# A change to a kernel

A Trainium2 kernel in raw Bass. Each change is traced through the code before it is run; then its result is given, and at the end why.

## The inputs

From the reference program:

~~~python
D_MODEL = 1024
BATCH = 1
SEQ = 2048
DEPTH = 1
D_MIX = D_MODEL
D_RG = D_MIX // 2
D_ML = D_MIX - D_RG
RG_BLOCKS = 8
RG_BLOCK_DIM = D_RG // RG_BLOCKS
RG_C = 8.0
ML_HEADS = 4
ML_HEAD_DIM = D_ML // ML_HEADS
ML_CHUNK = 64
CONV_WIDTH = 4
D_FF = 4 * D_MODEL
EPS = 1e-6
SPLIT_SIZES = (D_RG, D_RG, D_ML, D_ML, D_ML, D_ML, ML_HEADS, ML_HEADS)
D_IN = sum(SPLIT_SIZES)
kernel_name = "hymba_rglru_mlstm_sandwich_layer"
_drawn_inputs = setup_inputs
def setup_inputs(seed: int = 0) -> dict:
    key = jax.random.key(seed)
    ks = jax.random.split(key, 24)
    f32 = jnp.float32
    nrm = lambda k, shape, scale: jax.random.normal(k, shape, f32) * scale
    gain = lambda k, shape: 1.0 + 0.02 * jax.random.normal(k, shape, f32)
    u = jax.random.uniform(ks[9], (DEPTH, D_RG), f32, 0.9, 0.999)
    p = u ** (1.0 / RG_C)
    rg_lambda = jnp.log(p) - jnp.log1p(-p)
    ml_fgate_b = jnp.linspace(3.0, 6.0, ML_HEADS, dtype=f32)[None, :] + nrm(ks[13], (DEPTH, ML_HEADS), 0.1)
    return {
        "x": jax.random.normal(ks[0], (BATCH, SEQ, D_MODEL), f32),
        "pre_mix_gain": gain(ks[1], (DEPTH, D_MODEL)),
        "w_in": nrm(ks[2], (DEPTH, D_MODEL, D_IN), D_MODEL ** -0.5),
        "rg_conv_w": nrm(ks[3], (DEPTH, CONV_WIDTH, D_RG), CONV_WIDTH ** -0.5),
        "rg_conv_b": nrm(ks[4], (DEPTH, D_RG), 0.02),
        "rg_gate_r_w": nrm(ks[5], (DEPTH, RG_BLOCKS, RG_BLOCK_DIM, RG_BLOCK_DIM), RG_BLOCK_DIM ** -0.5),
        "rg_gate_r_b": nrm(ks[6], (DEPTH, D_RG), 0.02),
        "rg_gate_i_w": nrm(ks[7], (DEPTH, RG_BLOCKS, RG_BLOCK_DIM, RG_BLOCK_DIM), RG_BLOCK_DIM ** -0.5),
        "rg_gate_i_b": nrm(ks[8], (DEPTH, D_RG), 0.02),
        "rg_lambda": rg_lambda,
        "ml_conv_w": nrm(ks[10], (DEPTH, CONV_WIDTH, 2 * D_ML), CONV_WIDTH ** -0.5),
        "ml_conv_b": nrm(ks[11], (DEPTH, 2 * D_ML), 0.02),
        "ml_igate_b": nrm(ks[12], (DEPTH, ML_HEADS), 0.1),
        "ml_fgate_b": ml_fgate_b,
        "rg_out_gain": gain(ks[14], (DEPTH, D_RG)),
        "ml_out_gain": gain(ks[15], (DEPTH, D_ML)),
        "w_out": nrm(ks[16], (DEPTH, D_MIX, D_MODEL), D_MIX ** -0.5),
        "post_mix_gain": gain(ks[17], (DEPTH, D_MODEL)),
        "pre_mlp_gain": gain(ks[18], (DEPTH, D_MODEL)),
        "mlp_w_up": nrm(ks[19], (DEPTH, D_MODEL, D_FF), D_MODEL ** -0.5),
        "mlp_w_down": nrm(ks[20], (DEPTH, D_FF, D_MODEL), D_FF ** -0.5),
        "post_mlp_gain": gain(ks[21], (DEPTH, D_MODEL)),
    }
def setup_inputs(seed=0):
    import zlib
    import numpy as np
    out = dict(_drawn_inputs(seed))
    spreads = {}
    factors = {'rg_gate_r_b': 8.0,
     'rg_gate_i_b': 8.0,
     'ml_conv_b': 6.159,
     'ml_igate_b': 200.0,
     'rg_out_gain': 94.843,
     'ml_out_gain': 83.651,
     'post_mix_gain': 10.297,
     'pre_mlp_gain': 41.835,
     'post_mlp_gain': 55.589}
    for name, (base, spread) in spreads.items():
        noise = np.random.default_rng([zlib.crc32(name.encode()), seed]).standard_normal(out[name].shape)
        drawn = base * np.exp(spread * noise) if base else spread * noise
        out[name] = __import__('jax').numpy.asarray(drawn.astype(out[name].dtype))
    for name, factor in factors.items():
        out[name] = (out[name] * factor).astype(out[name].dtype)
    return out
~~~

## The kernel

This version passes the check below. Parts that the changes do not touch are left out, as marked.

~~~python
import math
from contextlib import ExitStack
import concourse.bass as bass
from concourse import mybir
F32 = mybir.dt.float32
F32R = mybir.dt.float32r
ALU = mybir.AluOpType
ACT = mybir.ActivationFunctionType
ds = bass.ds
P = 128
D = 1024
SEQ = 2048
KT = D // P
NG = 4
CHUNK = 128
# ... lines 16 to 18 left out
NC = SEQ // CHUNK
STEPS = NG * NT
DFF = 4096
# ... lines 22 to 46 left out
    def ready(self, step):
        return step + 1 + self.credit
    def freed(self, step):
        return step + 1 + self.base
# ... lines 51 to 67 left out
def build_mixers(nc, a, k, block):
    with ExitStack() as ctx:
# ... lines 70 to 161 left out
        squared, ms_made, std_made, rstd_made, scaled = (sem(n) for n in ("squared", "ms_made", "std_made", "rstd_made",
                                                                         "scaled"))
# ... lines 164 to 626 left out
        def _(act):
            s.give_credit(act, ACT_S)
            def ready(names, step):
                for n in names.split():
                    act.wait_ge(s[n], s.ready(step))
            def freed(names, step):
                for n in names.split():
                    act.wait_ge(s[n], s.freed(step))
            def copy_unit(u, p):
# ... lines 636 to 639 left out
                else:
                    freed({"v": "tr_v", "o": "tr_o", "g": "gg"}[u], p)
                    dst = {"v": v_t, "o": o_t, "g": g_x}[u][:]
# ... lines 643 to 858 left out
        def _(dve):
            s.give_credit(dve, DVE_S)
            dve.sem_inc(c_step, CPT)
            def ready(names, step):
                for n in names.split():
                    dve.wait_ge(s[n], s.ready(step))
            def freed(names, step):
                for n in names.split():
                    dve.wait_ge(s[n], s.freed(step))
# ... lines 868 to 1007 left out
            count = 0
# ... lines 1009 to 1037 left out
            def gate_log1p(p):
                nonlocal count
                dve.wait_ge(z_made, p + 1)
                count = fold_log1p(nc, dve, own, count, r_z[:], r_s[:], r_t[:], r_abs[:])
# ... lines 1042 to 1066 left out
            def decay_rates():
# ... lines 1068 to 1070 left out
                count = fold_log1p(nc, dve, own, count, lam_z[:], lam_s[:], lam_t[:], lam_o[:])
# ... lines 1072 to 1239 left out
class Tally:
    def __init__(self, sem, start):
        self.sem, self.start = sem, start
    def at(self, n):
        return self.sem, n + self.start
PRODUCTS = (("a11", "b11", 0, True), ("s3", "t3", 1, True), ("s2", "t2", 0, False), ("a22", "t4", 1, False),
            ("s1", "t1", 0, False), ("a12", "b21", 2, True), ("s4", "b22", 0, False))
FIRST_SET = (0, 5, 1, 2, 3, 4, 6)
EVERY_SET = tuple(range(7))
def build_output(nc, a, k, out, block):
    NB = 2
    TB = NC // NB
    HALVES = 2
    PAIRS = DFF // (2 * P)
    SETS = NB * PAIRS
# ... lines 1255 to 1258 left out
    with ExitStack() as ctx:
        base = k["u_at"]
        def at(kb, name, shape, dt=F32):
            return nc.alloc_sbuf_tensor_at("o_" + name, shape, dt, offset=base + int(kb * 1024))
# ... lines 1263 to 1272 left out
        def halves_of(tile):
            return [tile[:, 0:2], tile[:, 2:4]]
        def in_w(n):
            return [[t[2 * n + q].rearrange("p (k t) -> p k t", t=512) for q in range(2)] for t in (w_hi, w_lo)]
        form = {"b11": [halves_of(vb_hi[:, 0]), halves_of(vb_lo[:, 0])],
                "b21": [halves_of(vb_hi[:, 1]), halves_of(vb_lo[:, 1])],
                "b22": [halves_of(b22_hi[:]), halves_of(b22_lo[:])],
# ... lines 1280 to 1286 stand in the diff
        slot_lo = {n: at(w_at[n] + 2, n + "_lo", [P, 4, P], F32R) for n in w_at}
        up_raw = [at(116 + 8 * b, f"up_raw{b}", [P, KT, 2 * P]) for b in range(2)]
        sums = {n: at(140 + 2 * i, n + "_sum", [P, 4, P]) for i, n in enumerate(("s3", "s1", "s2", "s4"))}
        stage = [at(8, "stage0", [P, 2, 1024]), at(108, "stage1", [P, 2, 1024])]
        h1_t = [at(96 + 4 * b, f"h1_t{b}", [P, D]) for b in range(2)]
        v_t = at(104, "v_t", [P, D])
# ... lines 1293 to 1301 stand in the diff
        post_mlp = at(104, "post_mlp", [P, D])
        last_junk = at(96, "last_junk", [P, D])
# ... lines 1304 to 1306 left out
        s_rg, s_y = k["mm_rg"], k["mm_ml"]
# ... lines 1308 to 1311 left out
        up_mm, dn_mm = (Tally(x, after_mixers) for x in pe_sems[3:5])
        slot_hi_made, form_hi_made, snap, relu_made, down_hi_made, ff_hi_made = (
            Tally(x, after_mixers) for x in act_sems[8:14])
        sum_made, slot_lo_made, form_lo_made, joined, squared, down_lo_made, ff_lo_made, added = (
# ... lines 1316 to 1322 stand in the diff
        xh_in, xh0 = k["xh_in"], k["xh_in_base"]
        v_out = [Tally(x, k["v_out_base"]) for x in k["v_out"]]
        gains_in, gains0 = k["gains_in"], k["gains_in_base"]
        post_mlp_in = Tally(k["post_mlp_in"], k["post_mlp_in_base"])
        h1_out, rg_scale = [sem(f"h1_out{b}") for b in range(2)], sem("rg_scale")
        out_tiles = out[0].rearrange("(n p) d -> p n d", p=P)
        v_forms = k["v_d"].rearrange("p h (z k) t -> p h z k t", z=2)
        v_slabs = k["v_d"].rearrange("p h (z k) t -> p (h z) k t", z=2)
        parked_form = {"b11": v_forms[:, 0, 0], "b21": v_forms[:, 0, 1], "b22": v_forms[:, 1, 1]}
        parked_form |= {n: k["t_d"][:, i] for i, n in enumerate(("t1", "t3", "t2", "t4"))}
        def order_of(S):
# ... lines 1334 to 1342 stand in the diff
        def set_loops(engine, program):
            for b in range(2):
                program(0, b, 0)
            with engine.Fori(1, PAIRS // 2 - 1) as j:
# ... lines 1347 to 1365 left out
        def is_set(S, n):
            return isinstance(S, int) and S == n
# ... lines 1368 to 1379 left out
        def _(sp):
# ... lines 1381 to 1390 left out
            def park_out(n):
                sp.wait_ge(s["vhi"], s.ready(n))
                half, j = (n - TB) // 4, n % 4
                sp.dma_start(k["v_d"][:, half, :, j * P:(j + 1) * P], park[n % 2][:]).then_inc(v_out[n % 2].sem, 16)
            def load_up(pair, b):
                sp.dma_start(up_raw[b][:], up[:, :, ds(pair * (2 * P), 2 * P)]).then_inc(up_in[b].sem, 16)
            def store_ff(S, b, B):
                sp.wait_ge(*squared.at((S + 1) * 4))
                dst = k["ff_d"][:, ds((S - PAIRS * B) * 2, 2), B * 1024:(B + 1) * 1024]
# ... lines 1400 to 1407 stand in the diff
            def load_down(tile, b):
                sp.dma_start(down_raw[b][:], down[ds(tile * P, P), :]).then_inc(down_in[b].sem, 16)
# ... lines 1410 to 1417 stand in the diff
                        load_up((S + 2) % PAIRS, b)
                else:
                    load_up(S + (2 - PAIRS * B), b)
                if not is_set(S, 0):
# ... lines 1422 to 1427 stand in the diff
                    for i in range(2, 7):
                        load_form(i)
                if is_set(S, SETS - 2):
                    load_down(0, 0)
                    load_down(1, 1)
                if is_set(S, SETS - 1):
                    for p in range(2):
                        sp.wait_ge(*ff_out[p].at(16 * (PAIRS // 2 + 1)))
# ... lines 1436 to 1453 left out
            load_y(TB)
            load_y(TB + 1)
            for n in range(NC):
                if n + 2 < NC:
                    if n >= TB:
                        load_y(n + 2)
# ... lines 1460 to 1466 stand in the diff
            sp.dma_start(post_mlp[:], a["post_mlp_gain"][0].partition_broadcast(P)).then_inc(post_mlp_in.sem, 16)
            for p in range(2):
                sp.wait_ge(*ff_out[p].at(16 * PAIRS))
            chunk_loops(sp, down_chunk)
        @block.gpsimd
        def _(pool):
            def add_final(T):
                pool.wait_ge(s["fm"], s.ready(T))
# ... lines 1475 to 1490 stand in the diff
            for i in range(4):
                pool.dma_start(slab[:], v_slabs[:, :, i, :]).then_inc(slab_in.sem, 16)
                pool.wait_ge(*slab_in.at(16 * (i + 1)))
# ... lines 1494 to 1501 stand in the diff
            for T in range(NC):
                add_final(T)
            pool.wait_ge(*fin_out.at(16 * NC))
        @block.tensor
        def _(pe):
# ... lines 1507 to 1514 left out
            def project(n, part):
                bank, evac, done = ((rg_of(n), "mix_rg", s_rg["mm_rg"]), (ml_ps, "mix", s_y["mm_ml"]))[part]
                ks = range(part * 4, part * 4 + 4)
# ... lines 1518 to 1523 left out
                hi, lo = y_parts(n)
# ... lines 1525 to 1531 left out
            def transposes(n):
# ... lines 1533 to 1536 left out
                if n == TB // 2 + 1 or n == TB:
                    pe.wait_ge(s["vhi"], s.freed(n))
# ... lines 1539 to 1541 left out
                last.then_inc(s["tr"], 1)
            def up_set(j, b, B):
# ... lines 1544 to 1570 stand in the diff
                c = j * 2 + b
                pe.wait_ge(*down_lo_made.at((c + 1) * FC))
# ... lines 1573 to 1593 stand in the diff
        def _(act):
            s.give_credit(act, "mix_rg sq1 std1 sq2 std2 vhi sqf stdf")
            def ready(names, step):
                for n in names.split():
                    act.wait_ge(s[n], s.ready(step))
            def square_sum(src, n, T, junk=junk_ps.rearrange("p h d -> p (h d)")):
                nc.scalar.activation(junk, src, ACT.Square,
                                     accum_out=stat["ss" + n][:, ds(T, 1)]).then_inc(s["sq" + n], 1)
            def root(n, T):
                ready("ms" + n, T)
                nc.scalar.activation(stat["std" + n][:, ds(T, 1)], stat["ms" + n][:, ds(T, 1)], ACT.Sqrt
                                     ).then_inc(s["std" + n], 1)
            def scale_rg(n):
                act.wait_ge(s_rg["mm_rg"], s_rg.ready(n))
                if n == 1:
                    act.wait_ge(*k["y_stored"][0])
                if n > 1:
                    ready("v", n - 2)
                    act.wait_ge(h1_out[n % 2], (n // 2) * 16)
                nc.scalar.activation(h1_t[n % 2][:], rg_of(n).rearrange("p h d -> p (h d)"), ACT.Copy,
                                     scale=stat["s_rg"][:, n:n + 1]).then_inc(s["mix_rg"], 1)
            def copy_out_v(n):
                ready("tr", n)
                src = v_transposed(n)
                if n < TB:
                    half, j = n // 4, n % 4
                    nc.scalar.activation(raw_a[:, half, :, j * P:(j + 1) * P], src[:, 0:4], ACT.Copy)
                    nc.scalar.activation(raw_b[:, half, :, j * P:(j + 1) * P], src[:, 4:8], ACT.Copy
                                         ).then_inc(s["vhi"], 1)
                else:
# ... lines 1624 to 1647 stand in the diff
                    act.wait_ge(*up_in[b].at((j + 1) * 16))
                    src = of_pair(b, name)
                else:
                    act.wait_ge(*sum_made.at(S * 4 + (tuple(sums).index(name) + 1)))
# ... lines 1652 to 1657 stand in the diff
            def snapshot(S, j, b, n):
                p, bank, name = ((0, 0, "c11"), (1, 1, "c22"), (2, 0, "c21"))[n]
                act.wait_ge(*up_mm.at(S * 7 + (place(S, p) + 1)))
                if n == 0:
                    if is_set(S, 0):
                        act.wait_ge(*form_lo_made.at(6))
                    elif is_set(S, 1):
                        act.wait_ge(*v_out[0].at(16 * (TB // 2)))
                        act.wait_ge(*v_out[1].at(16 * (TB // 2)))
                    else:
                        act.wait_ge(*ff_out[b].at(j * 16))
                nc.scalar.activation(output_of(S, b, name), ps[:, set_banks[b][bank], :], ACT.Copy).then_inc(snap.sem, 1)
            def rectify(S, b):
                act.wait_ge(*up_mm.at(S * 7 + 7))
                nc.scalar.activation(output_of(S, b, "c12"), ps[:, set_banks[b][0], :], ACT.Relu).then_inc(relu_made.sem, 1)
            def next_slot(S, j, b, n):
                if isinstance(S, int) and S + 1 >= SETS:
                    return
                p = EVERY_SET[n]
                act.wait_ge(*up_mm.at(S * 7 + (place(S, p) + 1)))
                high_of_slot(S + 1, j + b, 1 - b, n)
            def down_high(c, tile, b):
                act.wait_ge(*down_in[tile % 2].at((c * 2 + (tile // 2 + 1)) * 16))
                nc.scalar.activation(w_hi[b * FC + tile], down_raw[tile % 2][:], ACT.Copy).then_inc(down_hi_made.sem, 1)
            def ff_high(c, tb):
                p = tb % 2
                act.wait_ge(*ff_in[p].at((c * 2 + (tb // 2 + 1)) * 16))
                for i in range(2):
                    nc.scalar.activation(ff_hi[p][:, 2 * i:2 * i + 2], ff_raw[p][:, 2 * i:2 * i + 2], ACT.Copy
# ... lines 1687 to 1758 stand in the diff
                square_sum(h1_t[b][:], "2", n)
# ... lines 1760 to 1766 stand in the diff
            def down_chunk(j, b):
                c = j * 2 + b
                last = isinstance(j, int) and c == CHUNKS - 1
                for tb in range(NT):
                    q = c * NT + tb
                    if not last or tb + 1 < NT:
                        if is_set(q, 0):
                            act.wait_ge(*up_mm.at(SETS * 7))
# ... lines 1775 to 1786 left out
            nc.scalar.activation(stat["s_rg"][:], stat["t_rg"][:], ACT.Sqrt).then_inc(rg_scale, 1)
            act.wait_ge(rg_scale, 3)
            scale_rg(0)
# ... lines 1790 to 1797 stand in the diff
            s.give_credit(dve, "mix ms1 rs1 h1m h1 ms2 rs2 v msf rsf fm")
            def ready(names, step):
                for n in names.split():
                    dve.wait_ge(s[n], s.ready(step))
            def mean(n, T):
                ready("sq" + n, T)
                nc.vector.tensor_scalar(stat["ms" + n][:, ds(T, 1)], stat["ss" + n][:, ds(T, 1)], 1.0 / D, EPS,
                                        ALU.mult, ALU.add).then_inc(s["ms" + n], 1)
# ... lines 1806 to 1809 left out
            def mixed(n):
                dve.wait_ge(gains_in, gains0 + 32)
                ready("mix_rg", n)
                dve.wait_ge(s_y["mm_ml"], s_y.ready(n))
                nc.vector.tensor_tensor(h1_t[n % 2][:], ml_ps.rearrange("p h d -> p (h d)"), h1_t[n % 2][:], ALU.add
                                        ).then_inc(s["mix"], 1)
            def residual_scale(n):
                inverse("1", n)
                ready("rs1", n)
                nc.vector.scalar_tensor_tensor(out=h1_t[n % 2][:], in0=h1_t[n % 2][:], scalar=stat["rs1"][:, n:n + 1],
                                               in1=post_mix[:], op0=ALU.mult, op1=ALU.mult).then_inc(s["h1m"], 1)
            def residual_add(n):
                ready("h1m", n)
                dve.wait_ge(xh_in[n % 2], xh0 + (n // 2 + 1) * 16)
                nc.vector.tensor_tensor(h1_t[n % 2][:], h1_t[n % 2][:], xh[n % 2][:], ALU.add).then_inc(s["h1"], 1)
            def normalised(n):
                inverse("2", n)
                ready("rs2", n)
# ... lines 1828 to 1854 stand in the diff
                dve.wait_ge(*slot_hi_made.at(S * 7 + (n + 1)))
                nc.vector.tensor_tensor(slot_lo[name][:], src, slot_hi[name][:].bitcast(F32), ALU.subtract
                                        ).then_inc(slot_lo_made.sem, 1)
            def next_slot(S, j, b, n):
                if not (isinstance(S, int) and S + 1 >= SETS):
# ... lines 1860 to 1866 stand in the diff
                dve.wait_ge(*snap.at(S * 3 + shot))
                dst = output_of(S, b, name)
                nc.vector.tensor_tensor(dst, ps[:, set_banks[b][bank], :], dst, ALU.add).then_inc(joined.sem, 1)
            def square(S, b, n):
                name = ("c21", "c22", "c11", "c12")[n]
                dst = output_of(S, b, name)
# ... lines 1873 to 1880 left out
            def down_low(count, tile, b):
                dve.wait_ge(*down_hi_made.at(count))
                nc.vector.tensor_tensor(w_lo[b * FC + tile], down_raw[tile % 2][:], w_hi[b * FC + tile].bitcast(F32),
                                        ALU.subtract).then_inc(down_lo_made.sem, 1)
            def ff_low(q, p, i):
                dve.wait_ge(*ff_hi_made.at(q * 2 + (i + 1)))
                part = slice(2 * i, 2 * i + 2)
                nc.vector.tensor_tensor(ff_lo[p][:, part], ff_raw[p][:, part], ff_hi[p][:, part].bitcast(F32),
# ... lines 1889 to 1915 stand in the diff
                    next_slot(S, j, b, 2)
                    square(S, b, 0)
                    next_slot(S, j, b, 3)
                    square(S, b, 1)
# ... lines 1920 to 1968 stand in the diff
                ready("rsf", T)
                nc.vector.scalar_tensor_tensor(out=acc[T][:], in0=acc[T][:], scalar=stat["rsf"][:, T:T + 1],
                                               in1=post_mlp[:], op0=ALU.mult, op1=ALU.mult).then_inc(s["fm"], 1)
            def down_chunk(j, b):
# ... lines 1973 to 1975 left out
                for tb in range(NT):
                    q = c * NT + tb
                    for g in range(GROUPS):
                        T, cols = tb * CPT + g // 2, slice(g % 2 * 512, (g % 2 + 1) * 512)
# ... lines 1980 to 2008 left out
def hybrid_layer(nc, a, out):
    with ExitStack() as ctx:
# ... lines 2011 to 2062 left out
        k["rows_d"] = nc.dram_tensor("rows_d", [2, NG * SEQ], F32).ap()
# ... lines 2064 to 2067 left out
        k["ff_d"] = nc.dram_tensor("ff_d", [P, DFF // P, SEQ], F32).ap()
# ... lines 2069 to 2091 left out
~~~

## The check

Each version is built for the chip and then run in the instruction-level simulator with its race detector on. The run must end, and the outputs must be finite and agree with the reference within bounds. A version can fail by a data race, a semaphore race, a deadlock, NaN or inf, wrong values, a read of memory that it has not written, or a refusal by the build. The simulator fills memory that was never written with NaN and refuses most reads of bytes that still belong to an earlier tile.

## Change 1, to the kernel above

~~~diff
--- before.py
+++ after.py
@@ -1280,7 +1280,9 @@
                 "t3": in_w(0), "t2": in_w(1), "t4": in_w(2), "t1": in_w(3)}
         first_raw = {"b11": raw_a[:, 0], "t1": raw_a[:, 0], "t3": raw_a[:, 1], "b21": raw_b[:, 0], "t4": raw_b[:, 0],
                      "b22": raw_b[:, 1], "t2": t2_raw[:]}
-        land = [at(0, "land0", [P, 4, 512]), at(32, "land1", [P, 4, 512])]
+        form2 = {"b11": [halves_of(at(32, "b11_hi2", [P, 4, 512], F32R)), halves_of(at(0, "b11_lo2", [P, 4, 512], F32R))],
+                 "t3": [halves_of(at(40, "t3_hi2", [P, 4, 512], F32R)), halves_of(at(96, "t3_lo2", [P, 4, 512], F32R))]}
+        form2 |= {PRODUCTS[n][1]: form[PRODUCTS[n - 2][1]] for n in range(2, 7)}
         slab, slab_sum = at(32, "slab", [P, 4, 512]), at(40, "slab_sum", [P, 4, 512])
         w_at = {"a11": 132, "a12": 136, "s3": 64, "s2": 68, "a22": 72, "s1": 76, "s4": 104}
         slot_hi = {n: at(w_at[n], n + "_hi", [P, 4, P], F32R) for n in w_at}
@@ -1293,9 +1295,9 @@
         park = [at(108 + 4 * b, f"park{b}", [P, KT, P]) for b in range(2)]
         stat = {n: at(148 + i / 16, n, [P, NC]) for i, n in enumerate(
             ("s_rg", "t_rg", "ss1", "ms1", "std1", "rs1", "ss2", "ms2", "std2", "rs2", "ssf", "msf", "stdf", "rsf"))}
-        acc_at = [0, 4, 16, 20, 24, 28, 48, 52, 56, 60, 40, 44, 88, 92, 8, 12]
+        acc_at = [0, 4, 16, 20, 32, 36, 48, 52, 56, 60, 40, 44, 88, 92, 8, 12]
         acc = [at(kb, f"acc{t}", [P, D]) for t, kb in enumerate(acc_at)]
-        down_raw = [at(32 + 4 * b, f"down_raw{b}", [P, D]) for b in range(2)]
+        down_raw = [at(24 + 4 * b, f"down_raw{b}", [P, D]) for b in range(2)]
         ff_raw = [at((140, 80)[b], f"ff_raw{b}", [P, FC, 512]) for b in range(2)]
         ff_hi = [at((116, 64)[b], f"ff_hi{b}", [P, FC, 512], F32R) for b in range(2)]
         ff_lo = [at((124, 72)[b], f"ff_lo{b}", [P, FC, 512], F32R) for b in range(2)]
@@ -1316,7 +1318,7 @@
             Tally(x, after_mixers) for x in dve_sems[12:20])
         t_made, slab_made = (Tally(x, n + 2) for x, n in zip(k["w_split"][6:8], k["w_split_base"][6:8]))
         slab_in, slab_out = (Tally(x, 16) for x in k["raw_in_o"])
-        ff_out, ff_in, down_in, land_in = ([Tally(x, 48) for x in k["y_first_in"][2 * i:2 * i + 2]] for i in range(4))
+        ff_out, ff_in, down_in, form_in = ([Tally(x, 48) for x in k["y_first_in"][2 * i:2 * i + 2]] for i in range(4))
         up_in = [Tally(x, n) for x, n in zip(k["v_back"], k["v_back_base"])]
         fin_out = Tally(k["fin_out"][0], k["fin_out_base"][0])
         y_in, y0 = k["y_in"], k["y_in_base"]
@@ -1334,9 +1336,6 @@
             return FIRST_SET if isinstance(S, int) and S == 0 else EVERY_SET
         def place(S, product):
             return order_of(S).index(product)
-        def quarter(slab_ap, name):
-            i = ("b11", "b21", "b12", "b22").index(name)
-            return slab_ap[:, i]
         def of_pair(b, name):
             f, d = int(name[1]) - 1, int(name[2]) - 1
             return up_raw[b][:, d * 4:d * 4 + 4, f * P:(f + 1) * P]
@@ -1400,8 +1399,12 @@
                 sp.dma_start(dst, stage[b][:]).then_inc(ff_out[b].sem, 16)
             def load_form(i):
                 if i >= 2:
-                    sp.wait_ge(*form_lo_made.at(14 + 2 * (i - 1)))
-                sp.dma_start(land[i % 2][:], parked_form[PRODUCTS[i][1]]).then_inc(land_in[i % 2].sem, 16)
+                    sp.wait_ge(*up_mm.at((PAIRS - 1) * 7 + (i - 1)))
+                    sp.wait_ge(*form_in[i % 2].at(32 * (i // 2)))
+                name = PRODUCTS[i][1]
+                for q in range(2):
+                    sp.dma_start(form2[name][1][q].bitcast(F32), parked_form[name][:, 2 * q:2 * q + 2]
+                                 ).then_inc(form_in[i % 2].sem, 16)
             def load_ff(c, tb):
                 src = k["ff_d"][:, ds(c * FC, FC), tb * 512:(tb + 1) * 512]
                 sp.dma_start(ff_raw[tb % 2][:], src).then_inc(ff_in[tb % 2].sem, 16)
@@ -1410,8 +1413,7 @@
             def up_set(j, b, B):
                 S = j * 2 + b
                 if is_set(S, 0):
-                    sp.wait_ge(*form_lo_made.at(8))
-                    load_up(1, 1)
+                    park_out(NC - 1)
                 sp.wait_ge(*slot_lo_made.at((S + 1) * 7))
                 if isinstance(j, int):
                     if S + 2 < SETS:
@@ -1422,6 +1424,8 @@
                     store_ff(S - 1, 1 - b, 0 if is_set(S, PAIRS) else B)
                 if is_set(S, PAIRS - 2):
                     sp.wait_ge(*slab_out.at(64))
+                    for p in range(2):
+                        sp.wait_ge(h1_out[p], 16 * TB)
                     load_form(0)
                     load_form(1)
                 if is_set(S, PAIRS - 1):
@@ -1460,7 +1464,8 @@
                     load_x(n + 2)
                 if n > TB:
                     park_out(n - 1)
-            park_out(NC - 1)
+            sp.wait_ge(*form_lo_made.at(8))
+            load_up(1, 1)
             set_loops(sp, up_set)
             sp.wait_ge(*up_mm.at(SETS * 7))
             load_ff(0, 1)
@@ -1475,16 +1480,12 @@
                 pool.dma_start(out_tiles[:, T:T + 1, :], acc[T][:], accum_op=ALU.add).then_inc(fin_out.sem, 16)
             def form_sums(b11, b12, b21, b22, t1, t3, t2, t4, n):
                 pool.tensor_tensor(t1, b12, b11, ALU.subtract).then_inc(t_made.sem, 1)
-                pool.wait_ge(*t_made.at(4 * n + 1))
+                pool.wait_ge(*t_made.at(n + 1))
                 pool.tensor_tensor(t3, b22, b12, ALU.subtract).then_inc(t_made.sem, 1)
                 pool.tensor_tensor(t2, b22, t1, ALU.subtract).then_inc(t_made.sem, 1)
-                pool.wait_ge(*t_made.at(4 * n + 3))
+                pool.wait_ge(*t_made.at(n + 3))
                 pool.tensor_tensor(t4, b21, t2, ALU.subtract).then_inc(t_made.sem, 1)
             pool.wait_ge(*k["mixer_done"])
-            pool.wait_ge(s["vhi"], s.ready(TB - 1))
-            pool.wait_ge(*form_lo_made.at(4))
-            r = first_raw
-            form_sums(r["b11"], r["t3"], r["b21"], r["b22"], r["t1"], r["t3"], r["t2"], r["t4"], 0)
             for b in range(2):
                 pool.wait_ge(*v_out[b].at(16 * (TB // 2)))
             pool.wait_ge(*form_lo_made.at(14))
@@ -1494,8 +1495,8 @@
                 pool.wait_ge(*slab_out.at(16 * i))
                 b11, b21, b12, b22 = (slab[:, n] for n in range(4))
                 t1, t3, t2, t4 = (slab_sum[:, n] for n in range(4))
-                form_sums(b11, b12, b21, b22, t1, t3, t2, t4, i + 1)
-                pool.wait_ge(*t_made.at(4 * (i + 2)))
+                form_sums(b11, b12, b21, b22, t1, t3, t2, t4, 8 + 4 * i)
+                pool.wait_ge(*t_made.at(8 + 4 * (i + 1)))
                 pool.dma_start(k["t_d"][:, :, i, :], slab_sum[:]).then_inc(slab_out.sem, 16)
             for b in range(2):
                 pool.wait_ge(h1_out[b], 16 * TB)
@@ -1544,27 +1545,28 @@
                 S = j * 2 + b
                 for n, p in enumerate(order_of(S)):
                     w, v, bank, begins = PRODUCTS[p]
-                    if is_set(S, 0) and w in ("a12", "s4"):
-                        transposes(NC - 2 if w == "a12" else NC - 1)
+                    if is_set(S, 0) and w in ("s3", "s4"):
+                        transposes(NC - 2 if w == "s3" else NC - 1)
                     pe.wait_ge(*slot_lo_made.at(S * 7 + (n + 1)))
                     if is_set(S, 0):
                         pe.wait_ge(*form_lo_made.at(2 * (n + 1)))
                     if is_set(S, PAIRS):
                         pe.wait_ge(*form_lo_made.at(14 + 2 * (n + 1)))
                     if n == 0:
-                        if isinstance(j, int) and j == 0:
-                            pe.wait_ge(s["mix"], s.ready(NC - 1))
+                        if is_set(S, 0):
                             pe.wait_ge(s["mix_rg"], s.ready(NC - 1))
-                            if b:
-                                pe.wait_ge(s["sq2"], s.ready(NC - 1))
+                        elif is_set(S, 1):
+                            pe.wait_ge(s["sq2"], s.ready(NC - 1))
                         else:
                             pe.wait_ge(*squared.at((S - 1) * 4))
+                    if is_set(S, 0) and w == "a12":
+                        pe.wait_ge(s["mix"], s.ready(NC - 1))
                     if w in ("s2", "a22", "s1"):
                         pe.wait_ge(*snap.at(S * 3 + ("s2", "a22", "s1").index(w) + 1))
                     if w == "s4":
                         pe.wait_ge(*joined.at(S * 3 + 2))
                     dst = ps[:, set_banks[b][bank], :]
-                    (f_hi, f_lo), w_h, w_l = form[v], slot_hi[w], slot_lo[w]
+                    (f_hi, f_lo), w_h, w_l = (form, form2)[B][v], slot_hi[w], slot_lo[w]
                     product(dst, [(w_h[:, c, :], w_l[:, c, :], f_hi[c // 2][:, c % 2, :], f_lo[c // 2][:, c % 2, :])
                                   for c in range(4)], begins).then_inc(up_mm.sem, 1)
             def down_chunk(j, b):
@@ -1573,21 +1575,27 @@
                 for tb in range(NT):
                     q = c * NT + tb
                     pe.wait_ge(*ff_lo_made.at((q + 1) * 2))
-                    if tb == 0 and isinstance(j, int) and c == 0:
-                        pe.wait_ge(*squared.at(SETS * 4))
                     for g in range(GROUPS):
                         G = q * GROUPS + g
+                        if isinstance(j, int) and c == 0 and tb == 0 and g in (0, 3):
+                            pe.wait_ge(*squared.at((SETS - 1 + (g == 3)) * 4))
                         if not (isinstance(j, int) and c == 0 and tb == 0):
                             pe.wait_ge(*added.at(G - 7))
                         toks, cols = slice(g // 2 * P, (g // 2 + 1) * P), slice(g % 2 * 512, (g % 2 + 1) * 512)
                         product(ps[:, g, :], [
                             (ff_hi[tb % 2][:, i, toks], ff_lo[tb % 2][:, i, toks], w_hi[b * FC + i][:, cols],
                              w_lo[b * FC + i][:, cols]) for i in range(FC)]).then_inc(dn_mm.sem, 1)
-            for n in range(1, NC):
+            for n in range(1, NC - 2):
                 project(n, 0)
                 if n >= 2:
                     transposes(n - 2)
                 project(n, 1)
+            project(NC - 2, 0)
+            transposes(NC - 4)
+            project(NC - 1, 0)
+            project(NC - 2, 1)
+            transposes(NC - 3)
+            project(NC - 1, 1)
             set_loops(pe, up_set)
             chunk_loops(pe, down_chunk)
         @block.scalar
@@ -1624,24 +1632,26 @@
                     if n >= TB + 2:
                         act.wait_ge(*v_out[n % 2].at(16 * ((n - TB) // 2)))
                     nc.scalar.activation(park[n % 2][:], src, ACT.Copy).then_inc(s["vhi"], 1)
-            def high_of_form(name, raw):
-                for q in range(2):
-                    nc.scalar.activation(form[name][0][q], raw[:, 2 * q:2 * q + 2], ACT.Copy).then_inc(form_hi_made.sem, 1)
-            def first_form(n):
+            def first_form(n, q):
                 name = PRODUCTS[FIRST_SET[n]][1]
-                if n == 0:
+                if n == 0 and q == 0:
                     ready("vhi", TB - 1)
                 if n == 2:
+                    act.wait_ge(s_rg["mm_rg"], s_rg.ready(NC - 1))
+                if n == 4:
                     act.wait_ge(s_y["mm_ml"], s_y.ready(NC - 1))
-                    act.wait_ge(s_rg["mm_rg"], s_rg.ready(NC - 1))
-                    act.wait_ge(*t_made.at(4))
+                if name[0] == "t":
+                    act.wait_ge(*t_made.at(("t1", "t3", "t2", "t4").index(name) * 2 + (q + 1)))
                 if n == 6:
                     ready("v", NC - 1)
-                high_of_form(name, first_raw[name])
+                nc.scalar.activation(form[name][0][q], first_raw[name][:, 2 * q:2 * q + 2], ACT.Copy
+                                     ).then_inc(form_hi_made.sem, 1)
             def second_form(n):
-                act.wait_ge(*land_in[n % 2].at(16 * (n // 2 + 1)))
-                act.wait_ge(*up_mm.at((PAIRS - 1) * 7 + (n + 1)))
-                high_of_form(PRODUCTS[n][1], land[n % 2])
+                name = PRODUCTS[n][1]
+                act.wait_ge(*form_in[n % 2].at(32 * (n // 2 + 1)))
+                for q in range(2):
+                    nc.scalar.activation(form2[name][0][q], form2[name][1][q].bitcast(F32), ACT.Copy
+                                         ).then_inc(form_hi_made.sem, 1)
             def high_of_slot(S, j, b, n):
                 name = PRODUCTS[order_of(S)[n]][0]
                 if name[0] == "a":
@@ -1652,6 +1662,10 @@
                     src = sums[name][:]
                 nc.scalar.activation(slot_hi[name][:], src, ACT.Copy).then_inc(slot_hi_made.sem, 1)
             def first_slot(n):
+                if n == 2:
+                    act.wait_ge(s_y["mm_ml"], s_y.ready(NC - 2))
+                if n == 3:
+                    act.wait_ge(s_y["mm_ml"], s_y.ready(NC - 1))
                 if n == 6:
                     ready("tr", NC - 1)
                 high_of_slot(0, 0, 0, n)
@@ -1687,72 +1701,53 @@
                                          ).then_inc(ff_hi_made.sem, 1)
             def up_set(j, b, B):
                 S = j * 2 + b
-                turn = is_set(S, PAIRS - 1)
+                ahead, turn, turned = (is_set(S, PAIRS + i) for i in (-2, -1, 0))
                 last = is_set(S, SETS - 1)
-                if not is_set(S, 0):
+                if is_set(S, 0):
+                    first_set()
+                else:
                     snapshot(S, j, b, 0)
                     next_slot(S, j, b, 0)
-                    if turn:
-                        second_form(0)
+                    if turned:
+                        second_form(4)
                     snapshot(S, j, b, 1)
                     next_slot(S, j, b, 1)
-                    if turn:
-                        second_form(1)
-                    if last:
-                        down_high(0, 0, 0)
-                        down_high(0, 1, 0)
+                    if ahead:
+                        second_form(0)
+                    if turned:
+                        second_form(5)
                     snapshot(S, j, b, 2)
-                else:
-                    first_form(2)
-                    ready("mix", NC - 1)
-                    square_sum(h1_t[1][:], "1", NC - 1)
-                    first_slot(2)
-                    root("1", NC - 1)
-                    first_form(3)
-                    first_slot(3)
-                    snapshot(S, j, b, 0)
-                    copy_out_v(NC - 2)
-                    ready("h1", NC - 1)
-                    act.dma_start(out_tiles[:, NC - 1:NC, :], h1_t[1][:]).then_inc(h1_out[1], 16)
-                    square_sum(h1_t[1][:], "2", NC - 1)
-                    first_form(4)
-                    root("2", NC - 1)
-                    first_slot(4)
-                    snapshot(S, j, b, 1)
-                    first_form(5)
-                    first_slot(5)
-                    snapshot(S, j, b, 2)
-                    first_form(6)
-                    copy_out_v(NC - 1)
-                    first_slot(6)
-                    next_slot(S, j, b, 0)
-                    next_slot(S, j, b, 1)
                 next_slot(S, j, b, 2)
+                if ahead:
+                    second_form(1)
+                if turned:
+                    second_form(6)
+                next_slot(S, j, b, 3)
                 if turn:
                     second_form(2)
+                next_slot(S, j, b, 4)
+                if last:
+                    down_high(0, 0, 0)
+                    down_high(0, 1, 0)
+                next_slot(S, j, b, 5)
+                if turn:
+                    second_form(3)
                 if last:
                     down_high(0, 2, 0)
                     down_high(0, 3, 0)
                     ff_high(0, 0)
-                next_slot(S, j, b, 3)
-                next_slot(S, j, b, 4)
-                next_slot(S, j, b, 5)
                 rectify(S, b)
                 next_slot(S, j, b, 6)
-                if turn:
-                    for n in range(3, 7):
-                        second_form(n)
             def tile_steps(n):
                 b = n % 2
                 ready("mix", n)
                 act.wait_ge(s["sq2"], s.freed(n))
                 square_sum(h1_t[b][:], "1", n)
                 root("1", n)
-                scale_rg(n + 1)
-                if n in (TB + 1, TB + 2):
-                    first_form(n - (TB + 1))
-                if n in (TB + 3, TB + 4):
-                    first_slot(n - (TB + 3))
+                if n < NC - 2:
+                    scale_rg(n + 1)
+                else:
+                    first_slot(2)
                 ready("h1", n)
                 act.dma_start(out_tiles[:, n:n + 1, :], h1_t[b][:]).then_inc(h1_out[b], 16)
                 act.wait_ge(s["sq1"], s.ready(n))
@@ -1760,7 +1755,46 @@
                 root("2", n)
                 if n:
                     copy_out_v(n - 1)
+                if n in (TB, TB + 1):
+                    first_form(n - TB, 0)
+                    first_form(n - TB, 1)
+                if n in (TB + 3, TB + 4):
+                    first_slot(n - (TB + 3))
+                if n == NC - 3:
+                    scale_rg(NC - 1)
+                    for i in range(4):
+                        first_form(2 + i // 2, i % 2)
+            def first_set():
+                n = NC - 1
+                first_form(4, 0)
+                ready("mix", n)
+                act.wait_ge(s["sq2"], s.freed(n))
+                square_sum(h1_t[1][:], "1", n)
+                first_slot(3)
+                root("1", n)
+                first_form(4, 1)
+                snapshot(0, 0, 0, 0)
+                first_slot(4)
+                for q in range(2):
+                    first_form(5, q)
+                copy_out_v(n - 1)
+                ready("h1", n)
+                act.dma_start(out_tiles[:, n:n + 1, :], h1_t[1][:]).then_inc(h1_out[1], 16)
+                square_sum(h1_t[1][:], "2", n)
+                snapshot(0, 0, 0, 1)
+                root("2", n)
+                first_slot(5)
+                for q in range(2):
+                    first_form(6, q)
+                snapshot(0, 0, 0, 2)
+                copy_out_v(n)
+                first_slot(6)
+                next_slot(0, 0, 0, 0)
+                next_slot(0, 0, 0, 1)
             def final_sums(T):
+                if T == 0:
+                    for b in range(2):
+                        act.wait_ge(h1_out[b], 16 * TB)
                 act.wait_ge(*added.at(((CHUNKS - 1) * NT + T // CPT) * GROUPS + (T % CPT + 1) * 2))
                 square_sum(acc[T][:], "f", T, last_junk[:])
                 root("f", T)
@@ -1790,8 +1824,6 @@
             for n in range(NC - 1):
                 tile_steps(n)
             set_loops(act, up_set)
-            for b in range(2):
-                act.wait_ge(h1_out[b], 16 * TB)
             chunk_loops(act, down_chunk)
         @block.vector
         def _(dve):
@@ -1828,27 +1860,38 @@
                 dve.wait_ge(s["tr"], s.freed(n))
                 nc.vector.scalar_tensor_tensor(out=v_t[:], in0=h1_t[n % 2][:], scalar=stat["rs2"][:, n:n + 1],
                                                in1=pre_mlp[:], op0=ALU.mult, op1=ALU.mult).then_inc(s["v"], 1)
-            def low_of_form(count, name, raw):
+            def low_of_form(count, dst, raw, hi):
+                dve.wait_ge(*form_hi_made.at(count + 1))
+                nc.vector.tensor_tensor(dst, raw, hi.bitcast(F32), ALU.subtract).then_inc(form_lo_made.sem, 1)
+            def first_form(n, q):
+                name = PRODUCTS[FIRST_SET[n]][1]
+                low_of_form(2 * n + q, form[name][1][q], first_raw[name][:, 2 * q:2 * q + 2], form[name][0][q])
+            def second_form(n):
+                hi, lo = form2[PRODUCTS[n][1]]
                 for q in range(2):
-                    dve.wait_ge(*form_hi_made.at(2 * count + q + 1))
-                    nc.vector.tensor_tensor(form[name][1][q], raw[:, 2 * q:2 * q + 2], form[name][0][q].bitcast(F32),
-                                            ALU.subtract).then_inc(form_lo_made.sem, 1)
-            def first_form(n):
-                name = PRODUCTS[FIRST_SET[n]][1]
-                low_of_form(n, name, first_raw[name])
-            def second_form(n):
-                low_of_form(7 + n, PRODUCTS[n][1], land[n % 2])
-            def slot_sums(S, j, b):
-                if not is_set(S, 0):
-                    dve.wait_ge(*slot_lo_made.at(S * 7))
-                dve.wait_ge(*up_in[b].at((j + 1) * 16))
-                a11, a12, a21, a22 = (of_pair(b, n) for n in ("a11", "a12", "a21", "a22"))
-                for n, (name, x, y, op) in enumerate((("s3", a11, a21, ALU.subtract), ("s1", a21, a22, ALU.add),
-                                                      ("s2", sums["s1"][:], a11, ALU.subtract),
-                                                      ("s4", a12, sums["s2"][:], ALU.subtract))):
-                    if n >= 2:
-                        dve.wait_ge(*sum_made.at(S * 4 + n))
-                    nc.vector.tensor_tensor(sums[name][:], x, y, op).then_inc(sum_made.sem, 1)
+                    low_of_form(14 + 2 * n + q, lo[q], lo[q].bitcast(F32), hi[q])
+            def token_sum(n, q):
+                r, ks = first_raw, slice(2 * q, 2 * q + 2)
+                if n == 0 and q == 0:
+                    dve.wait_ge(s["vhi"], s.ready(TB - 1))
+                    dve.wait_ge(*form_lo_made.at(2))
+                if n == 3 and q == 0:
+                    dve.wait_ge(*form_lo_made.at(4))
+                if n:
+                    dve.wait_ge(*t_made.at(2 * n))
+                dst, x, y = (("t1", "t3", "b11"), ("t3", "b22", "t3"), ("t2", "b22", "t1"), ("t4", "b21", "t2"))[n]
+                nc.vector.tensor_tensor(r[dst][:, ks], r[x][:, ks], r[y][:, ks], ALU.subtract).then_inc(t_made.sem, 1)
+            def slot_sum(S, j, b, n):
+                a11, a12, a21, a22 = (of_pair(b, x) for x in ("a11", "a12", "a21", "a22"))
+                name, x, y, op = (("s3", a11, a21, ALU.subtract), ("s1", a21, a22, ALU.add),
+                                  ("s2", sums["s1"][:], a11, ALU.subtract), ("s4", a12, sums["s2"][:], ALU.subtract))[n]
+                if n == 0:
+                    if not is_set(S, 0):
+                        dve.wait_ge(*slot_lo_made.at(S * 7))
+                    dve.wait_ge(*up_in[b].at((j + 1) * 16))
+                if n >= 2:
+                    dve.wait_ge(*sum_made.at(S * 4 + n))
+                nc.vector.tensor_tensor(sums[name][:], x, y, op).then_inc(sum_made.sem, 1)
             def low_of_slot(S, j, b, n):
                 name = PRODUCTS[order_of(S)[n]][0]
                 src = of_pair(b, name) if name[0] == "a" else sums[name][:]
@@ -1860,7 +1903,8 @@
                     low_of_slot(S + 1, j + b, 1 - b, n)
             def next_sums(S, j, b):
                 if not (isinstance(S, int) and S + 1 >= SETS):
-                    slot_sums(S + 1, j + b, 1 - b)
+                    for n in range(4):
+                        slot_sum(S + 1, j + b, 1 - b, n)
             def join(S, b, n):
                 p, bank, name, shot = ((3, 1, "c21", 3), (4, 0, "c22", 2), (5, 2, "c11", 1))[n]
                 dve.wait_ge(*up_mm.at(S * 7 + (place(S, p) + 1)))
@@ -1889,27 +1933,10 @@
                                         ALU.subtract).then_inc(ff_lo_made.sem, 1)
             def up_set(j, b, B):
                 S = j * 2 + b
-                turn = is_set(S, PAIRS - 1)
+                ahead, turn, turned = (is_set(S, PAIRS + i) for i in (-2, -1, 0))
+                last = is_set(S, SETS - 1)
                 if is_set(S, 0):
-                    n = NC - 1
-                    mixed(n)
-                    first_form(2)
-                    mean("1", n)
-                    low_of_slot(0, 0, 0, 2)
-                    first_form(3)
-                    residual_scale(n)
-                    low_of_slot(0, 0, 0, 3)
-                    residual_add(n)
-                    first_form(4)
-                    mean("2", n)
-                    low_of_slot(0, 0, 0, 4)
-                    normalised(n)
-                    first_form(5)
-                    low_of_slot(0, 0, 0, 5)
-                    join(S, b, 0)
-                    first_form(6)
-                    join(S, b, 1)
-                    low_of_slot(0, 0, 0, 6)
+                    first_set()
                     next_sums(S, j, b)
                     next_slot(S, j, b, 0)
                     next_slot(S, j, b, 1)
@@ -1920,49 +1947,97 @@
                 else:
                     next_sums(S, j, b)
                     next_slot(S, j, b, 0)
-                    if turn:
+                    if turned:
+                        second_form(4)
+                    next_slot(S, j, b, 1)
+                    if ahead:
                         second_form(0)
-                    next_slot(S, j, b, 1)
-                    if is_set(S, SETS - 1):
-                        down_low(1, 0, 0)
-                        down_low(2, 1, 0)
+                    if turned:
+                        second_form(5)
                     join(S, b, 0)
                     next_slot(S, j, b, 2)
-                    if turn:
+                    if ahead:
                         second_form(1)
+                    if turned:
+                        second_form(6)
                     join(S, b, 1)
                     square(S, b, 0)
                     next_slot(S, j, b, 3)
                     if turn:
                         second_form(2)
-                    if is_set(S, SETS - 1):
-                        down_low(3, 2, 0)
-                        down_low(4, 3, 0)
-                        ff_low(0, 0, 0)
-                        ff_low(0, 0, 1)
                     square(S, b, 1)
                 join(S, b, 2)
                 next_slot(S, j, b, 4)
+                if last:
+                    down_low(1, 0, 0)
+                    down_low(2, 1, 0)
                 square(S, b, 2)
                 next_slot(S, j, b, 5)
+                if turn:
+                    second_form(3)
+                if last:
+                    down_low(3, 2, 0)
+                    down_low(4, 3, 0)
+                    ff_low(0, 0, 0)
+                    ff_low(0, 0, 1)
                 square(S, b, 3)
                 next_slot(S, j, b, 6)
-                if turn:
-                    for n in range(3, 7):
-                        second_form(n)
+            def amid_squares(n, i):
+                if n == TB + 1:
+                    first_form(0, i)
+                if n == TB + 2:
+                    token_sum(0, i)
+                if n == TB + 3:
+                    token_sum(1, i)
+                if n == TB + 4:
+                    token_sum(2, i)
+                if n == TB + 5:
+                    token_sum(3, i)
+                if n in (TB + 2, TB + 3) and i:
+                    first_form(1, n - (TB + 2))
+                if n in (TB + 3, TB + 4):
+                    slot_sum(0, 0, 0, (n - (TB + 3)) * 2 + i)
+                if n == TB + 5 and i == 0:
+                    low_of_slot(0, 0, 0, 0)
+                if n == TB + 6:
+                    low_of_slot(0, 0, 0, 1 + i)
+            def up_to_residual(n):
+                mean("1", n)
+                residual_scale(n)
+                residual_add(n)
             def tile_steps(n):
                 mixed(n)
+                amid_squares(n, 0)
+                up_to_residual(n)
+                amid_squares(n, 1)
+                if n < NC - 2:
+                    mean("2", n)
+                    normalised(n)
+                if n == NC - 3:
+                    for i in range(4):
+                        first_form(2 + i // 2, i % 2)
+            def first_set():
+                n = NC - 1
+                mixed(n)
+                mean("2", n - 1)
+                normalised(n - 1)
+                first_form(4, 0)
                 mean("1", n)
-                if n in (TB + 1, TB + 2):
-                    first_form(n - (TB + 1))
-                if n == TB + 3:
-                    slot_sums(0, 0, 0)
+                first_form(4, 1)
+                low_of_slot(0, 0, 0, 3)
                 residual_scale(n)
                 residual_add(n)
+                low_of_slot(0, 0, 0, 4)
+                first_form(5, 0)
                 mean("2", n)
-                if n in (TB + 3, TB + 4):
-                    low_of_slot(0, 0, 0, n - (TB + 3))
+                first_form(5, 1)
                 normalised(n)
+                low_of_slot(0, 0, 0, 5)
+                join(0, 0, 0)
+                for q in range(2):
+                    first_form(6, q)
+                join(0, 0, 1)
+                low_of_slot(0, 0, 0, 6)
             def final(T):
                 mean("f", T)
                 inverse("f", T)
~~~

### Trace

1. Hunks in order.
- Allocation: `land` is removed. `form2` gives b11 at 32/0 KiB and t3 at 40/96 KiB; products 2..6 reuse `form` of product n-2.
- `acc[4]`, `acc[5]` move to 32/36; `down_raw` moves to 24/28.
- `land_in` is renamed `form_in`; `quarter` is removed.
- SP `load_form`: two DMAs into the F32R lo halves through `.bitcast(F32)`, with new waits on `up_mm` and `form_in`.
- SP: `park_out(NC-1)` and `load_up(1, 1)` swap places; `h1_out` waits precede `load_form(0)`.
- Pool: the first `form_sums` is removed; `t_made` counts become 8 + 4i.
- PE: the transposes move, the `mix` wait moves to a12, `form2` serves B=1, the `squared` waits are split, the projection tail is reordered.
- ACT and DVE: half-wise `first_form`, in-place `second_form`, `token_sum`, `slot_sum`, `first_set`; the `h1_out` wait moves into `final_sums`.
Constants: NC=16, TB=8, PAIRS=16, SETS=32.

2. Operand legality of `load_form`. `sp.dma_start(form2[name][1][q].bitcast(F32), parked_form[name][...])` goes from SP. The Trainium skill, "DMA: Bandwidth & Descriptors", states that a float32r destination always casts and that casting is for GpSimd only. The bitcast makes both sides F32, so no cast is asked for. DVE then runs `tensor_tensor(lo[q], lo[q].bitcast(F32), hi[q].bitcast(F32))` in place over the same elements, so the PE reads bytes last written as F32R. Whether the builder objects to an F32 DMA write into an F32R tensor, the Trainium skill does not say. This point stays open.

3. `form2` mapping. Product forms in order are b11, t3, t2, t4, t1, b21, b22. So form2 gives t2→form[b11], t4→form[t3], t1→form[t2], b21→form[t4], b22→form[t1]. `load_form(i)` for i≥2 overwrites the form of product i-2 and waits `up_mm.at(105 + i - 1)`. For i=2 that is 106, product 0 of set 15 finished; for i=6 it is 110, product 4 finished. Each is the last reader. ACT's write of hi follows through `form_in`.

4. `form_in` counts. Is 32 met by a mix of DMAs? `load_form(2)` waits `form_in[0].at(32)` before issuing, and i=4 waits 64, i=6 waits 96. At most one pair is in flight per semaphore. ACT waits 32·(n//2+1): 32 for n=0, 64 for n=2, 128 for n=6. Each is the full total of the DMAs issued up to then, since the next pair is held only by that total and adds after it.

5. New buffers at 0, 32, 40, 96 KiB. 32 and 40 alias `slab` and `slab_sum`; SP waits `slab_out.at(64)` before `load_form(0)`, and ACT's hi write follows `form_in`. 96..104 aliases both `h1_t`; SP now waits `h1_out[p]` ≥ 128, eight stores each. ACT's `square_sum(h1_t[1], "2", 15)` and DVE's `normalised(15)` precede `slot_lo_made.at(105)`, which SP waits for in set 14. `last_junk` at 96 is written in `final_sums`, after `added`, hence after all up products. `acc[0]`, `acc[1]`, `acc[4]`, `acc[5]`, `acc[10]`, `acc[11]` are written after down matmuls, which follow set 31 on the PE. Moving `down_raw` to 24/28 keeps the loads of set 30 off form2's b11 hi. The places of `vb_hi`, `raw_a` and others (lines 1263 to 1272) are left out.

6. `t_made`. DVE makes 8 increments: token_sum n=0..3, q=0,1. `token_sum(n)` waits `at(2n)`, both halves of the previous sum. t1 overwrites raw b11 after `form_lo_made.at(2)`, and t4 overwrites raw b21 after `at(4)`; the lo ops themselves wait on ACT's hi copies. ACT waits index·2+q+1: t1 1..2, t3 3..4, t2 5..6, t4 7..8, matching DVE order. Pool trip 0 uses n=8: waits 9, 11, then 12; trip 3 uses n=20: 21, 23, 24. Pool starts after `form_lo_made.at(14)`, later than all eight DVE increments, so the two producers never interleave.

7. `form_hi_made` order. ACT: forms 0, 1 (tiles 8, 9) give 1..4; forms 2, 3 at tile 13 give 5..8; `first_set` gives 9..14; second forms 0, 1 in set 14, 2, 3 in set 15, 4..6 in set 16 give 15..28. DVE issues in the same order and waits count+1. On DVE, `first_form(1, 0)` comes at tile 10 and `(1, 1)` at tile 11, so `form_lo_made` reaches 4 before `token_sum(3, 0)` at tile 13. The PE's `at(14 + 2(n+1))` matches.

8. Deadlock around tile 13. ACT's `scale_rg(15)` waits `mm_rg` 15, `v` 13 and `h1_out[1]` ≥ 112 (stores of tiles 1..13, seven). PE's `project(15, 0)` follows `transposes(12)`, which needs `v` 12, available; its waits (lines 1518 to 1523) are left out. ACT's `first_form(2..3)` needs `t_made` ≤ 6 and `mm_rg` 15. DVE waits for these hi copies after `normalised(13)`, so `v` 13 exists. `mixed(14)` needs `project(14, 1)`, which needs `mix` 13. ACT's `first_slot(2)` waits `mm_ml` 14 and `sum_made` 1; DVE's `low_of_slot(0,0,0,2)` comes after `residual_add(14)`, and ACT reaches the slot before `ready("h1", 14)`. No cycle forms.

9. `h1_t[1]` reuse. `scale_rg(15)` overwrites it after `v` 13 and the store of tile 13; ACT's own square of tile 13 is closed by `root("2", 13)` waiting `ms2`. `h1_t[0]` is read by the deferred `normalised(14)` and has no later writer before step 5's load.

10. First sets. `normalised(14)` waits `tr` freed, transposes(13), issued before `project(15, 1)`. PE at s3 runs `transposes(14)` needing `v` 14; DVE gives it after `mixed(15)` and `mean("2", 14)`. `normalised(15)` needs transposes(14), already issued. ACT `snapshot(0,..,0)` waits `form_lo_made.at(6)` and `up_mm` 3; `slot_lo` 3 and `form_lo` 6 precede. s2 needs slot 4, form 8, snap 1; a22 needs slot 5, form 10, snap 2, and ACT's snap 2 follows `ready("h1", 15)`, which DVE gives ahead of `low_of_slot(4)`. s4 runs `transposes(15)`, then ACT `first_slot(6)`. SP's `load_up(1, 1)` waits `form_lo` 8, and `park_out(15)` comes before any wait depending on it. The bank map `set_banks` and the bank of `junk_ps` are left out.

11. Sets 15 and 16. SP waits `slot_lo_made.at(112)` before `load_form(2..6)` in set 15: it stands at the top of `up_set`, `(S + 1) * 7` = 112. Increment 112 is `low_of_slot(16, .., 6)`? Set 0's slots give 1..7, set S's slots give 7S+1..7S+7, so 112 is the last slot of set 15, made during set 14. The loads then proceed. In set 15 ACT's `second_form(2)` needs `up_mm` 106 and `second_form(3)` 107, both reachable. In set 16 product 4 needs `form_lo` 24, made after `next_slot(16, 0)`; forms 5, 6 precede the ops products 5, 6 depend on. `snapshot(16,..,2)` follows `second_form(5)`, whose load waited 109. All are satisfiable.

12. Down start. g=0 waits `squared.at(124)`, set 30 drained; g=3 waits 128. This fits set 30 owning banks 0..2 and set 31 banks from 3, which the left-out map decides. In set 31 `down_high(0,0..1,0)` overwrites w forms after `next_slot`, which returns at once; the last wait is `snapshot(31,..,2)`, product 2 done (`up_mm` 220). w index 0,1 is `in_w(0)` = form[t3] = form2[t4], read by product 3. Corrected against DVE and ACT order: ACT holds no wait beyond 220 before `down_high(0, 0, 0)`, whose only wait is `down_in`, loaded in set 30. Product 3 (a22·t4) waits `snap` 2 and runs alongside. In the old code these bytes held t3, read by product 1, covered by `snapshot(.., 1)`. Now ACT writes `w_hi[0]` while the PE may read it. Likewise `down_high(0, 2..3, 0)` writes form[t2] = form2[t1], read by product 4, with no wait on 222. The body of `down_high` shows one wait only.

13. Weighing. Step 12 shows an ACT write of `w_hi[0..3]` unordered against PE reads of products 3 and 4 in set 31, on printed lines and whatever the schedule. Step 2's refusal is possible but unsupported. The forecast is a data race.

Verdict before the run: it fails with a data race (chance of passing: 10 in 100).

### Result

The version failed with a data race.

~~~text
RaceCondition: Single-core race (core 0)
WRITE(w_hi0) without proper synchronization with prior op READ(w_hi0) which is PE instruction #6664, but this WRITE is only synchronized with PE instructions through #6661.
Prior Instruction I-8965 :  PE Matmult out=[dt.float32@o_ps_set+3072:[[4096, 128], [1, 512]]] in=[dt.float32r@w_hi0_set:[[1024, 128], [1, 512]], dt.float32r@o_a22_lo_6087_set:[[512, 128], [1, 128]]] start_tensor_calc=False stop_tensor_calc=False tile_size=(128, 128) tile_position=(0, 0) 
Current Instruction I-12607 : ACT Activation wait:S[m_x_second_in0]>=64 out=[dt.float32r@w_hi0_set:[[1024, 128], [1, 1024]]] in=[dt.float32@o_down_raw0_6133_set:[[1024, 128], [1, 1024]], 0, 1, 0] func=ActivationFunctionType.Copy  update:S[m_vtok]++1
~~~

## Trying a fix

Step 12 found it. PE #6664 reads `w_hi0` with `a22_lo`, product 3; ACT I-12607 is `down_high(0, 0, 0)`, ordered only through #6661. Tiles 0 and 1 must wait for `up_mm` 221, tiles 2 and 3 for 222; `up_set` alone holds both unguarded calls.

~~~diff
--- before.py
+++ after.py
@@ -1728,4 +1728,5 @@
                 next_slot(S, j, b, 4)
                 if last:
+                    act.wait_ge(*up_mm.at(S * 7 + (place(S, 3) + 1)))
                     down_high(0, 0, 0)
                     down_high(0, 1, 0)
@@ -1734,4 +1735,5 @@
                     second_form(3)
                 if last:
+                    act.wait_ge(*up_mm.at(S * 7 + (place(S, 4) + 1)))
                     down_high(0, 2, 0)
                     down_high(0, 3, 0)
~~~

The waits put each write of `w_hi[0..3]` after its last read; `down_low` follows through `down_hi_made`. Products 3 and 4 need snaps 2 and 3 of set 31, which ACT issues before either wait, so no cycle forms. No count changes. The remaining risk is a fault hidden behind the first: the left-out places under `down_raw` at 24 and 28 KiB, the bank map for groups 0 to 2, or values. Chance of passing: 82 in 100.

The patched version passed the check.

The run confirms a cure for tiles 0 and 1; the patched version was not run on a chip. Tiles 2 and 3 must indeed come after 222, but "both unguarded calls" is false if, as is likely, the left-out reload of `down_raw[0]` waits for `down_low(1, 0, 0)`, which follows `join(S, b, 2)` and `up_mm` 223. The second wait is then spare and untested alone.

## Why change 1 failed

An overwrite must be ordered after the last read of its bytes: here ACT's write after the PE's read, by a wait of its own or through a chain of waits. Before the change tiles 2 and 3 held t2, read last by product 2, and `snapshot(S, j, b, 2)` covered it. The Trainium skill, "Trainium Architecture — The Big Picture", says engines are ordered only by semaphores, so a chip could multiply overwritten t4 data (not run).

The trace in hindsight. Step 12 decided it, with the right pair and the count 220.

False steps:
- Step 4, "held only by that total": `load_form` for i ≥ 2 also waits `up_mm.at((PAIRS - 1) * 7 + (i - 1))`.
- Step 10, "`up_mm` 3": product 0 is first in `FIRST_SET`, so that snapshot waits for `up_mm` 1.
- Step 13, `w_hi[0..3]` unordered "on printed lines": they show this only for `w_hi[0]` and `w_hi[1]`. Step 12's "with no wait on 222" overlooks that the later tiles reuse `down_raw`, whose reload is left out.

Step 2's doubt is settled for the build, which accepted the bitcast DMAs; chip behaviour is not run. Steps 5, 8 and 10, and step 12's bank split, rested on left-out lines; the patched version passed.

To carry over. When a change remaps which operand lives in a shared buffer, recount for every later writer of that buffer which product now reads it last, and check that the writer's waits, directly or through the engines they wait for, reach that count, above all in a final trip where helpers return early and skip their waits.
